# A change to a kernel

A Trainium2 kernel in raw Bass. Each change is traced through the code before it is run; then its result is given, and at the end why.

## The inputs

From the reference program:

~~~python
D_MODEL = 2048
BATCH = 1
SEQ = 512
DEPTH = 1
D_PLE = 256
RMS_EPS = 1e-6
POOL_WINDOWS = (2, 4, 8, 16)
N_POOL_GROUPS = 4
POOL_GROUP_DIM = 128
D_POOL = N_POOL_GROUPS * POOL_GROUP_DIM
N_HEADS = 12
QK_NOPE_DIM = 128
QK_ROPE_DIM = 64
QK_HEAD_DIM = QK_NOPE_DIM + QK_ROPE_DIM
V_HEAD_DIM = 128
Q_LORA_RANK = 512
KV_LORA_RANK = 512
D_ATTN = N_HEADS * V_HEAD_DIM
ROPE_THETA = 10000.0
Q_BLOCK = 128
D_MIX = D_POOL + D_ATTN
D_IN = D_POOL + Q_LORA_RANK + KV_LORA_RANK + QK_ROPE_DIM
PEER_HEADS = 8
PEER_N_KEYS = 128
PEER_N_EXPERTS = PEER_N_KEYS * PEER_N_KEYS
PEER_TOPK = 16
PEER_HALF_DIM = 128
PEER_QUERY_DIM = 2 * PEER_HALF_DIM
PEER_TOKEN_CHUNK = 128
PEER_V_SCALE = 0.5
kernel_name = "hymba_pool_mla_peer_block"
_drawn_inputs = setup_inputs
def setup_inputs(seed: int = 0) -> dict:
    key = jax.random.key(seed)
    ks = jax.random.split(key, 24)
    f32 = jnp.float32
    nrm = lambda k, shape, sc: jax.random.normal(k, shape, f32) * sc
    gain = lambda k, shape: 1.0 + 0.02 * jax.random.normal(k, shape, f32)
    L = DEPTH
    return {
        "x": jax.random.normal(ks[0], (BATCH, SEQ, D_MODEL), f32),
        "p": jax.random.normal(ks[1], (DEPTH, BATCH, SEQ, D_PLE), f32),
        "positions": jnp.broadcast_to(jnp.arange(SEQ, dtype=jnp.int32), (BATCH, SEQ)),
        "mix_norm_g": gain(ks[2], (L, D_MODEL)),
        "w_in": nrm(ks[3], (L, D_MODEL, D_IN), D_MODEL ** -0.5),
        "pool_w": nrm(ks[4], (L, N_POOL_GROUPS, POOL_GROUP_DIM, POOL_GROUP_DIM), POOL_GROUP_DIM ** -0.5),
        "pool_scale": gain(ks[5], (L, D_POOL)),
        "q_norm_g": gain(ks[6], (L, Q_LORA_RANK)),
        "w_uq": nrm(ks[7], (L, Q_LORA_RANK, N_HEADS * QK_HEAD_DIM), Q_LORA_RANK ** -0.5),
        "kv_norm_g": gain(ks[8], (L, KV_LORA_RANK)),
        "w_ukv": nrm(ks[9], (L, KV_LORA_RANK, N_HEADS * (QK_NOPE_DIM + V_HEAD_DIM)), KV_LORA_RANK ** -0.5),
        "w_o": nrm(ks[10], (L, D_MIX, D_MODEL), D_MIX ** -0.5),
        "ffn_norm_g": gain(ks[11], (L, D_MODEL)),
        "peer_wq": nrm(ks[12], (L, D_MODEL, PEER_HEADS * PEER_QUERY_DIM), D_MODEL ** -0.5),
        "peer_sub_keys": nrm(ks[13], (L, PEER_HEADS, 2, PEER_N_KEYS, PEER_HALF_DIM), PEER_HALF_DIM ** -0.5),
        "peer_u": nrm(ks[14], (L, PEER_N_EXPERTS, D_MODEL), D_MODEL ** -0.5),
        "peer_v": nrm(ks[15], (L, PEER_N_EXPERTS, D_MODEL), PEER_V_SCALE),
        "ple_norm_g": gain(ks[16], (L, D_MODEL)),
        "ple_w_gate": nrm(ks[17], (L, D_MODEL, D_MODEL), D_MODEL ** -0.5),
        "ple_w_proj": nrm(ks[18], (L, D_PLE, D_MODEL), D_PLE ** -0.5),
        "final_norm_g": gain(ks[19], (D_MODEL,)),
    }
def setup_inputs(seed=0):
    import zlib
    import numpy as np
    out = dict(_drawn_inputs(seed))
    spreads = {}
    factors = {'pool_scale': 18.488,
     'q_norm_g': 5.738,
     'kv_norm_g': 4.477,
     'ple_norm_g': 64.0,
     'final_norm_g': 8.472,
     'ffn_norm_g': 5.907}
    for name, (base, spread) in spreads.items():
        noise = np.random.default_rng([zlib.crc32(name.encode()), seed]).standard_normal(out[name].shape)
        drawn = base * np.exp(spread * noise) if base else spread * noise
        out[name] = __import__('jax').numpy.asarray(drawn.astype(out[name].dtype))
    for name, factor in factors.items():
        out[name] = (out[name] * factor).astype(out[name].dtype)
    return out
~~~

## The kernel

This version passes the check below. Parts that the changes do not touch are left out, as marked.

~~~python
from contextlib import ExitStack
import concourse.bass as bass
import numpy as np
from concourse import mybir
F32 = mybir.dt.float32
F32R = mybir.dt.float32r
BF16 = mybir.dt.bfloat16
U32 = mybir.dt.uint32
I32 = mybir.dt.int32
ALU = mybir.AluOpType
ACT = mybir.ActivationFunctionType
AX = mybir.AxisListType
P = 128
T = 512
D = 2048
DC = D // P
TC = T // P
EPS = 1e-6
HEADS = 12
LC = 512 // P
# ... lines 21 to 27 left out
TD = 384
TCD = TD // P
# ... lines 30 to 47 left out
U_PROJ = U_PEER + N_PEER
U_GATE = U_PROJ + 2
C_IDENT, C_IOTA, C_MASK, C_DUP = 0, 128, 256, 384
C_GAIN = 512
G_MIX, G_FFN, G_PLE, G_FIN, G_Q, G_KV, G_POOL = (C_GAIN + o for o in (0, 16, 32, 48, 64, 68, 72))
N_GAIN = 76
# ... lines 54 to 62 left out
G_MIX = ROWS // PER_G
def build_block(nc, x_t, p_t, positions, gains, consts, rope_cols, pool_inv, w_in, pool_w, w_head, w_v,
                w_o, w_q, keys, u_t, u_rows, v, w_proj, w_gate, out_t):
    ctx = ExitStack()
    with ctx:
# ... lines 68 to 81 left out
        x2_hi = at("x2_hi", two, [P, TC, DC, P], F32R)
        x2_lo = at("x2_lo", two + 32 * K, [P, TC, DC, P], F32R)
        ident = at("ident", rest, [P, P])
        iota = at("iota", rest + 512, [P, P])
        ones = at("ones", rest + K, [P, P])
        ident_b = at("ident_b", rest + K + 512, [P, P], BF16)
        mask_b = at("mask_b", rest + K + 768, [P, P], BF16)
        gain = at("gain", rest + 2 * K, [P, N_GAIN])
# ... lines 90 to 94 left out
        rinv = at("rinv", rest + 3 * K, [P, T])
        table = at("table", rest + 5 * K, [P, T])
        acc = table
        x_rows = at("x_rows", rest + 7 * K, [P, D])
# ... lines 99 to 113 left out
        l_hi = [at(f"l_hi{i}", two + 16 * K * i, [P, LC, T], F32R) for i in range(2)]
        l_lo = [at(f"l_lo{i}", two + 16 * K * i + 8 * K, [P, LC, T], F32R) for i in range(2)]
        sq_l = at("sq_l", two + 32 * K, [P, LC, T])
        rinv_l = at("rinv_l", two + 42 * K, [P, T])
# ... lines 118 to 162 left out
        row_acc = at("row_acc", one + 35 * K, [P, D])
        row = [at(f"row{i}", o, [P, D]) for i, o in enumerate((two + 24 * K, two + 56 * K, one + 43 * K, one + 51 * K))]
# ... lines 165 to 168 left out
        proj = at("proj", one, [P, DC, T])
        g_pre = at("g_pre", one + 56 * K, [P, T])
        g_sig = at("g_sig", one + 58 * K, [P, T])
        g_mul = at("g_mul", one + 60 * K, [P, T])
        bank = [ctx.enter_context(nc.psum_tensor(f"bank{i}", [P, T], F32)) for i in range(8)]
        def sem(name):
            return ctx.enter_context(nc.semaphore(name))
# ... lines 176 to 190 left out
        stat_sum, stat_var, stat_std, stat_inv = (sem(f"stat_{n}") for n in ("sum", "var", "std", "inv"))
# ... lines 192 to 223 left out
        acc_step = sem("acc_step")
# ... lines 225 to 245 left out
        e_scaled, e_gelu, e_gated, e_hi, e_ready = (
            sem(f"e_{n}") for n in ("scaled", "gelu", "gated", "hi", "ready"))
# ... lines 248 to 250 left out
        row_in = [sem(f"row_in{i}") for i in range(4)]
        row_done = sem("row_done")
        acc_zero = sem("acc_zero")
        dots_gelu, mix_ready = sem("dots_gelu"), sem("mix_ready")
        acc_turned, acc_added = sem("acc_turned"), sem("acc_added")
        p_in = sem("p_in")
        p_hi, p_ready = sem("p_hi"), sem("p_ready")
        x3_hi_ready, x3_ready, h3_sq = (sem(f"x3_{n}") for n in ("hi", "ready", "sq"))
# ... lines 259 to 264 stand in the diff
        ROPE_STEPS = 11
        ACC = DC + 1
        def a_slot(m, par):
            return m if m or not par else GROUP
        def head_block(j):
            return j if j < HEAD_HALF else j - HEAD_HALF + 8
        def chunk(tensor, n):
            if isinstance(n, int):
                return tensor[:, n, :]
            return tensor[:, bass.ds(n, 1), :].rearrange("p a t -> p (a t)")
        def tokens(ap):
            return ap.rearrange("p (t k) -> p t k", k=P)
# ... lines 277 to 290 left out
        def _(sp):
            def load_unit(u, halves, parts=(0, 1)):
                for s in parts:
                    if not isinstance(u, int) or u > 0:
                        sp.wait_ge(lo_ready, 2 * u - 1 + s)
                    dst, src = halves(s)
                    sp.dma_start(dst, src).then_inc(raw_loaded[s], 16)
# ... lines 298 to 303 left out
            sp.dma_start(gain[:, :], gains).then_inc(small_in, 16)
            for i in range(4):
                if i < 2:
                    load_unit(0, packed(w_in, 0), parts=(i,))
                sp.dma_start(h[:, 4 * i:4 * i + 4, :], x_t[:, 4 * i:4 * i + 4, :]).then_inc(x_in[i], 16)
            sp.dma_start(ident[:, :], consts[:, C_IDENT:C_IDENT + P]).then_inc(const_in, 16)
            sp.dma_start(iota[:, :], consts[:, C_IOTA:C_IOTA + P]).then_inc(const_in, 16)
            sp.dma_start(mask_f[:, :], consts[:, C_MASK:C_MASK + P]).then_inc(const_in, 16)
            sp.dma_start(dup[:, :], consts[:, C_DUP:C_DUP + P]).then_inc(const_in, 16)
            sp.dma_start(rope_c[:, :], rope_cols).then_inc(const_in, 16)
            sp.dma_start(p_inv[:, :, :], pool_inv).then_inc(const_in, 16)
            sp.dma_start(pool_wt[:, :, :], pool_w).then_inc(const_in, 16)
            sp.dma_start(pos_i[:, :], positions.to_broadcast([P, T])).then_inc(const_in, 16)
            with sp.Fori(1, N_IN) as n:
# ... lines 318 to 324 left out
            sp.wait_ge(pool_mixed, 4)
            for i in range(4):
                sp.dma_start(h[:, 4 * i:4 * i + 4, :], x_t[:, 4 * i:4 * i + 4, :]).then_inc(x_again, 16)
            sp.wait_ge(zeros_made, 1)
            for n in range(2, HEADS):
                load_unit(n + U_HEAD, head_w(n))
                if n - 2 < 2 * PUT_TB:
                    b, half = divmod(n - 2, 2)
                    sp.dma_start(g_dram[b, :, 64 * half:64 * half + 64, :],
                                 zeros[:, :].rearrange("p (i t) -> p i t", t=TB)).then_inc(zeros_stored, 16)
            with sp.Fori(0, DC) as n:
                load_unit(n + U_WO, packed(w_o, n))
            load_unit(U_WQ, packed(w_q, 0))
            sp.wait_ge(weights_used, U_WQ)
            sp.dma_start(k_all[:, :, :], keys).then_inc(keys_in, 16)
            load_unit(U_WQ + 1, packed(w_q, 1))
            with sp.Fori(1, PH) as i:
# ... lines 342 to 346 left out
            def store_block(b, s):
                sp.wait_ge(g_out, (TB // OH) * 2 * (b + 1))
                sp.dma_start(g_dram[b + PUT_TB], g_blk[s][:, :, :]).then_inc(g_stored[s], 16)
            with sp.Fori(0, ONE_TB // 2 - 2) as b2:
# ... lines 351 to 358 left out
            for s in range(2):
                sp.wait_ge(g_stored[s], 16 * (ONE_TB // 2))
            sp.wait_ge(gates_put, 16 * TOPK * PH)
            sp.wait_ge(spill_stored, 16 * N_GROUPS)
            def load_g(g, par):
                sp.dma_start(g_tile[par][:, :, :, :],
                             g_dram[:, :, bass.ds(g * GROUP, GROUP), :].rearrange("b j i t -> j b i t")
                             ).then_inc(g_in[par], 16)
                sp.dma_start(h_pre[par][:, :], h_dram[g]).then_inc(h_in[par], 16)
            def peer_group(g, par, first=False, last=False):
# ... lines 369 to 374 left out
                elif not last:
                    sp.wait_ge(e_gated, GROUP * g)
# ... lines 377 to 383 left out
            with sp.Fori(1, N_GROUPS // 2 - 1) as g2:
                peer_group(2 * g2, 0)
                peer_group(2 * g2 + 1, 1)
            peer_group(N_GROUPS - 2, 0)
            sp.wait_ge(row_done, 2 * ROWS)
            sp.dma_start(pt[:, :, :], p_t).then_inc(p_in, 16)
            peer_group(N_GROUPS - 1, 1, last=True)
            for n in range(2):
# ... lines 392 to 400 stand in the diff
            def passes(out, blk, slot, m_hi, m_lo, first, last):
                pe.matmul(out, w_hi[slot][:, blk, :], m_hi, start=first, stop=False)
                pe.matmul(out, w_hi[slot][:, blk, :], m_lo, start=False, stop=False)
                return pe.matmul(out, w_lo[slot][:, blk, :], m_hi, start=False, stop=last)
            def half_in(u, s):
                pe.wait_ge(lo_ready, 2 * u + 1 + s)
            def unit(u, slot, out, x_hi, x_lo, before=None, quarter_done=None):
                for b in range(16):
                    if b % 8 == 0:
                        half_in(u, b // 8)
                    if before:
                        before(b)
                    mm = passes(out, b, slot, x_hi(b), x_lo(b), b == 0, b == 15)
                    if b == 15:
                        mm.then_inc(weights_used, 1)
# ... lines 416 to 423 left out
            def unit_x1(u, slot, k, **more):
                unit(u, slot, bank[k][:, :], all_x1(x1_hi), all_x1(x1_lo), **more)
            def unit_x2(u, slot, k, **more):
                unit(u, slot, tokens(bank[k][:, :]), all_x2(x2_hi), all_x2(x2_lo), **more)
            def unit_dense(u, slot, k, **more):
                unit(u, slot, tokens(bank[k][:, 0:TD]), dense_x2(x2_hi), dense_x2(x2_lo), **more)
# ... lines 430 to 434 left out
            def x_sum(quarter):
                if quarter == 1:
                    pe.wait_ge(pool_step, DC - 1)
                    pe.matmul(bank[7][:, :], ones[:, :], x_acc[:, :], start=True, stop=True).then_inc(stat_sum, 1)
            unit_x1(1, 1, 1, quarter_done=x_sum)
            with pe.Fori(1, 3) as i:
                in_unit(2 * i, 0)
                in_unit(2 * i + 1, 1)
            def latent_sum(i):
                pe.wait_ge(lat_sq, i + 1)
                pe.wait_ge(stat_var, i + 1)
                for c in range(LC):
                    mm = pe.matmul(bank[7][:, :], ones[:, :], sq_l[:, c, :], start=(c == 0), stop=(c == LC - 1))
                mm.then_inc(stat_sum, 1)
            latent_sum(0)
            with pe.Fori(0, 2) as i:
# ... lines 451 to 458 left out
            def project(part, u, slot, out, lat):
                for c in range(LC):
                    blk = head_block(LC * part + c)
                    if blk % 8 == 0:
                        half_in(u, blk // 8)
                    mm = passes(out[:, :], blk, slot, l_hi[lat][:, c, :], l_lo[lat][:, c, :], c == 0, c == LC - 1)
                mm.then_inc((q_done, r_done, weights_used)[part], 1)
            def scores(hd):
                pe.wait_ge(act_proj, 2 * hd + 2)
                pe.wait_ge(dve_proj, hd + 1)
                for t in range(TC):
                    n = (t + 1) * P
                    ts = slice(t * P, n)
# ... lines 472 to 476 left out
            def turn_probs(hd, t):
# ... lines 478 to 483 left out
                for c in range(t + 1):
                    mm = pe.transpose(out[:, c * P:(c + 1) * P], prob[:, t * (t + 1) // 2 + c, :], ident[:, :])
                mm.then_inc(turned, 1)
            def mix_head(hd, par):
# ... lines 488 to 490 left out
                for c in range(TC):
                    mm = pe.matmul(bank[6][:, c * P:T], v_h[par][:, c, :], prob_t[:, c, c * P:T],
                                   start=(c == 0), stop=(c == TC - 1))
                mm.then_inc(mixed, 1)
# ... lines 495 to 508 left out
            pe.wait_ge(lat_ready, 2 * LC)
# ... lines 510 to 515 left out
            def values(n):
                slot = (U_V + n) % 2
                for t in range(TC):
                    ts = slice(t * P, (t + 1) * P)
# ... lines 520 to 524 left out
                    for c in range(LC):
                        if t == 0 and c % 2 == 0:
                            half_in(U_V + n, c // 2)
# ... lines 528 to 531 left out
                        mm = pe.matmul(out, l_lo[1][:, c, ts], hi_c, start=False, stop=(c == LC - 1))
                    mm.then_inc(v_made if t < TC - 1 else weights_used, 1)
# ... lines 534 to 545 left out
            with pe.Fori(0, (HEADS - 2) // 2) as i:
# ... lines 547 to 560 left out
            with pe.Fori(1, DC // 2) as i:
# ... lines 562 to 564 left out
            def key_scores(n, k):
                pe.wait_ge(q_ready, n + 1)
                for t in range(TC):
                    mm = pe.matmul(bank[2 + k][:, t * P:(t + 1) * P], q_f[k][:, t * P:(t + 1) * P],
                                   chunk(k_all, n), start=True, stop=True)
                mm.then_inc(s_done, 1)
            pe.wait_ge(x2_ready, DC)
            unit_x2(U_WQ, U_WQ % 2, 0)
            pe.wait_ge(acc_step, ACC)
            pe.matmul(bank[7][:, :], ones[:, :], acc[:, :], start=True, stop=True).then_inc(stat_sum, 1)
# ... lines 575 to 591 left out
            with pe.Fori(2, PH) as hd:
# ... lines 593 to 595 left out
            def sparse_rows(i):
                if i >= 2:
                    pe.wait_ge(rows_out, i - 1)
                for j in range(4):
                    out = bank[6 + i % 2][:, j * P:(j + 1) * P]
                    pe.matmul(out, x2_hi[:, TCD, 4 * i + j, :], ident_r[:, :], start=True, stop=False)
                    mm = pe.matmul(out, x2_lo[:, TCD, 4 * i + j, :], ident_r[:, :], start=False, stop=True)
                mm.then_inc(rows_made, 1)
# ... lines 604 to 611 left out
            pe.matmul(bank[2][:, 0:2], rinv[:, TD:T], ident[:, 0:2], start=True, stop=True).then_inc(col_made, 1)
# ... lines 613 to 617 left out
            for i in range(3):
                for t in range(1, TCD):
                    mm = pe.transpose(bank[i][:, t * P:(t + 1) * P],
                                      sel[i][:, t, :, :].rearrange("p h k -> p (h k)"), ident[:, :])
                mm.then_inc(hk_turned, 1)
            for e in range(6, ALONE):
                alone(e)
            def g_group(q, s, first=False):
                pe.wait_ge(oh_g, q + 1)
                for half in range(2):
# ... lines 628 to 630 left out
                    for t in range(4):
                        o = 4 * half + t
                        mm = pe.matmul(out[:, t * P:(t + 1) * P], one_ij[s][:, 1, o, :], one_g[s][:, o, :],
                                       start=True, stop=True)
                    mm.then_inc(g_done, 1)
# ... lines 636 to 640 left out
            def turn_acc(i):
                if i >= 2:
                    pe.wait_ge(acc_added, i - 1)
                for j in range(4):
                    c = 4 * i + j
                    mm = pe.transpose(bank[6 + i % 2][:, j * P:(j + 1) * P], row_acc[:, c * P:(c + 1) * P], ident[:, :])
                mm.then_inc(acc_turned, 1)
            g_block(0, 0)
            g_block(1, 1)
            with pe.Fori(1, ONE_TB // 2 - 1) as b2:
# ... lines 651 to 658 left out
            def second_product(g, par, q, u, slot, first=False):
                if q == 0:
                    pe.wait_ge(e_ready, GROUP * g + GROUP)
                half_in(u, 0)
                half_in(u, 1)
                for c in range(4):
                    if not (first and q == 0):
                        pe.wait_ge(v_added, 16 * g + 4 * q - 3 + c)
                    for m in range(GROUP):
                        a = a_slot(m, par)
                        mm = passes(bank[2 + c][:, 0:TD], 4 * m + c, slot, a_hi[a][:, :], a_lo[a][:, :],
                                    m == 0, m == GROUP - 1)
                    mm.then_inc(v_done if c < 3 else weights_used, 1)
# ... lines 672 to 685 left out
            with pe.Fori(1, N_GROUPS // 2 - 1) as g2:
# ... lines 687 to 691 left out
            for n in range(DC):
                u, b = U_PROJ + n // 8, n % 8 * 2
                if n % 4 == 0:
                    half_in(u, n // 4 % 2)
# ... lines 696 to 698 left out
                    pe.wait_ge(v_added, 16 * N_GROUPS - 5 + n)
                for c in range(2):
                    mm = passes(bank[n % 4][:, :], b + c, u % 2, pt_hi[:, c, :], pt_lo[:, c, :], c == 0, c == 1)
                mm.then_inc(weights_used if n % 8 == 7 else proj_done, 1)
            pe.wait_ge(x3_ready, DC)
            pe.wait_ge(act_proj_out, DC // 2)
            pe.wait_ge(dve_proj_out, DC // 2)
            unit_x2(U_GATE, U_GATE % 2, 0)
# ... lines 707 to 718 stand in the diff
                for s in halves:
                    act.wait_ge(raw_loaded[s], 16 * u + 16)
                    if s == 0 and not (isinstance(u, int) and u < 2):
                        act.wait_ge(weights_used, u - 1)
                    act.activation(w_hi[slot][:, 8 * s:8 * s + n, :], raw[s][:, 0:n, :], ACT.Copy)\
                       .then_inc(hi_ready, 1)
            def alone():
# ... lines 726 to 732 stand in the diff
                    hi(0, 0, halves=(i,))
                act.wait_ge(x_in[i], 16)
                for c in range(4 * i, 4 * i + 4):
                    act.activation(x1_hi[:, c, :], h[:, c, :], ACT.Copy, scale=gain[:, c:c + 1])\
                       .then_inc(x1_hi_ready, 1)
                if i == 3:
                    hi(1, 1)
                for c in range(4 * i, 4 * i + 4):
# ... lines 741 to 747 stand in the diff
            def latent_sq(i):
                act.wait_ge(in_out, 4 * i + 4)
                act.activation(sq_l[:, :, :], z[:, 4 * i:4 * i + 4, :], ACT.Square).then_inc(lat_sq, 1)
            def latent_hi(i):
                for c in range(LC):
                    act.wait_ge(lat_norm, 4 * i + c + 1)
# ... lines 754 to 767 stand in the diff
            act.activation(key_r[:, :], bank[6][:, :], ACT.Copy).then_inc(key_ready, 1)
            hi(U_HEAD0, U_HEAD0 % 2, n=HEAD_HALF)
            def head_q(hd):
                act.wait_ge(q_done, hd + 1)
                act.activation(q_n[:, :], bank[0][:, :], ACT.Copy, scale=SCALE).then_inc(act_proj, 1)
            def head_k(u):
                act.wait_ge(weights_used, u + 1)
# ... lines 775 to 791 left out
            def head(hd, slot, n=HEAD_HALF):
                u = hd + U_HEAD
                hi(u + 1, 1 - slot, n=n)
# ... lines 795 to 800 left out
            hi(U_V, U_V % 2)
            head_q(0)
            head_k(U_HEAD0)
            for n in range(1, N_V):
                hi(U_V + n, (U_V + n) % 2)
            for g in range(4):
                act.wait_ge(pool_mixed, g + 1)
                act.activation(x1_hi[:, g, :], bank[6 + g % 2][:, :], ACT.Copy,
                               scale=gain[:, G_POOL - C_GAIN + g:G_POOL - C_GAIN + g + 1]).then_inc(pool_hi, 1)
            hi(U_HEAD + 1, (U_HEAD + 1) % 2, n=HEAD_HALF)
            head_exp(0)
            with act.Fori(0, (HEADS - 2) // 2) as i:
# ... lines 813 to 818 left out
            def residual_out(n, k):
                hi(n + U_WO + 1, (U_WO + 1 + k) % 2)
                alone()
                act.wait_ge(h_ready, n + 1)
                act.activation(chunk2(x2_hi, n), tokens(chunk(h, n)), ACT.Copy,
                               scale=gain[:, bass.ds(n + G_FFN - C_GAIN, 1)])\
                   .then_inc(x2_hi_ready, 1)
                if not isinstance(n, int):
                    alone()
                    act.wait_ge(acc_step, n)
                act.activation(bank[2 + k][:, :], chunk(h, n), ACT.Square).then_inc(h_sq, 1)
            residual_out(0, 0)
            residual_out(1, 1)
            with act.Fori(1, DC // 2) as i:
# ... lines 833 to 839 left out
                act.wait_ge(gate_in, hd + 1)
                act.activation(b_exp[:, :, :], b_exp[:, :, :], ACT.Exp).then_inc(gate_exp, 1)
            def spill(n, k, u):
                if not isinstance(n, int) or n >= 1:
                    alone()
                    act.wait_ge(spill_stored, 16 * n)
                act.wait_ge(weights_used, u + 1)
                act.activation(h_out[:, :], bank[4 + k][:, 0:TD], ACT.Copy).then_inc(spill_out, 1)
# ... lines 848 to 854 stand in the diff
                u = 4 * i + U_WQ - 2
                hi(u + 1, (U_WQ + 1) % 2)
                score_out(2 * i - 1, 1)
                hi(u + 2, U_WQ % 2)
                spill(2 * i - 2, 0, u + 1)
                hi(u + 3, (U_WQ + 1) % 2)
                score_out(2 * i, 0)
                hi(u + 4, U_WQ % 2)
# ... lines 863 to 865 left out
            with act.Fori(2, PH) as i:
# ... lines 867 to 872 left out
            for e in range(ALONE):
                hi(U_ALONE + e + 1, (U_ALONE + e + 1) % 2)
# ... lines 875 to 894 left out
            def g_block(b, s, last=False):
                g_evict(b, s, 0)
                hi(b + U_BLOCK + 1, (U_BLOCK + 1 + s) % 2, halves=(0,))
                g_evict(b, s, 1)
                hi(b + U_BLOCK + 1, (U_BLOCK + 1 + s) % 2, halves=(1,))
# ... lines 900 to 905 left out
            with act.Fori(1, ONE_TB // 2 - 1) as b2:
# ... lines 907 to 921 left out
            def third_hi(c):
                act.wait_ge(v_added, 16 * (N_GROUPS - 1) + c + 1)
                act.wait_ge(acc_added, c // 4 + 1)
                act.activation(x2_hi[:, :, c, :], tokens(h[:, c, :]), ACT.Copy,
                               scale=gain[:, G_PLE - C_GAIN + c:G_PLE - C_GAIN + c + 1]).then_inc(x3_hi_ready, 1)
                if c >= 2:
                    act.wait_ge(acc_step, ACC + c)
                act.activation(sq_h[c % 2][:, :], h[:, c, :], ACT.Square).then_inc(h3_sq, 1)
            def peer_group(g, par, first=False, last=False):
                p = g * GROUP + 1
                if first:
                    hi(peer_unit(g, 1), peer_slot(1, par))
                    act.wait_ge(g_done, 2 * (TB // OH) * ONE_TB)
                    gelu(0)
                    hi(peer_unit(g, 2), peer_slot(2, par))
                    gated_hi(0, a_slot(0, par))
                    activate(p, a_slot(1, par))
                else:
                    hi(peer_unit(g, 1), peer_slot(1, par))
                    activate(p, a_slot(1, par))
                    hi(peer_unit(g, 2), peer_slot(2, par))
                activate(p + 1, a_slot(3, par))
                activate(p + 2, a_slot(2, par))
                if not last:
                    hi(peer_unit(g, 3), peer_slot(3, par))
                    activate(p + 3, a_slot(0, 1 - par))
                for q in range(4):
                    k = 4 + q - (1 if last else 0)
                    hi(peer_unit(g, k), peer_slot(k, par))
# ... lines 951 to 955 left out
            with act.Fori(1, G_DOT // 2) as g2:
# ... lines 957 to 960 left out
            with act.Fori(G_DOT // 2, N_GROUPS // 2 - 1) as g2:
# ... lines 962 to 965 left out
            for c in range(2):
                act.activation(pt_hi[:, c, :], pt[:, c, :], ACT.Copy).then_inc(p_hi, 1)
            peer_group(N_GROUPS - 1, 1, last=True)
            hi(U_PROJ + 1, (U_PROJ + 1) % 2)
            for n in range(0, DC, 2):
                if n == 8:
                    hi(U_GATE, U_GATE % 2)
# ... lines 973 to 979 stand in the diff
                act.wait_ge(gate_pre, n + 1)
                act.activation(g_sig[:, :], g_pre[:, :], ACT.Sigmoid).then_inc(gate_sig, 1)
                alone()
                act.wait_ge(h_end, n + 1)
                act.activation(bank[2 + k][:, :], chunk(h, n), ACT.Square).then_inc(end_sq, 1)
            act.wait_ge(gate_pre, 1)
# ... lines 986 to 996 stand in the diff
                for s in halves:
                    dve.wait_ge(hi_ready, 2 * u + s + 1)
# ... lines 999 to 1009 stand in the diff
                if c % 4 == 0 and c < 8:
                    lo(0, 0, halves=(c // 4,))
                dve.wait_ge(x1_hi_ready, c + 1)
                dve.scalar_tensor_tensor(x1_lo[:, c, :], h[:, c, :], gain[:, c:c + 1],
                                         x1_hi[:, c, :].bitcast(F32), ALU.mult, ALU.subtract).then_inc(x1_ready, 1)
            lo(1, 1)
            dve.wait_ge(const_in, 16 * 8)
            dve.tensor_copy(ident_b[:, :], ident[:, :]).then_inc(consts_done, 1)
# ... lines 1018 to 1029 left out
            rope_do(dve.tensor_copy(ang[:, :], pos_i[:, :]))
            rope_do(dve.tensor_scalar(ang[:, :], ang[:, :], rope_c[:, 0:1], None, ALU.mult))
            rope_do(dve.tensor_scalar(turn[:, :], ang[:, :], 1 / two_pi, magic, ALU.mult, ALU.add))
            rope_do(dve.tensor_scalar(turn[:, :], turn[:, :], -magic, None, ALU.add))
            for c in (c1, c2, c3):
                rope_do(dve.scalar_tensor_tensor(ang[:, :], turn[:, :], -c, ang[:, :], ALU.mult, ALU.add))
            rope_do(dve.tensor_scalar(ang[:, :], ang[:, :], rope_c[:, 1:2], None, ALU.add))
            rope_do(dve.tensor_scalar(turn[:, :], ang[:, :], float(np.float32(np.pi)), -two_pi, ALU.is_gt, ALU.mult))
# ... lines 1038 to 1049 stand in the diff
                                             rinv_l[:, :], ALU.mult, ALU.mult).then_inc(lat_norm, 1)
                for c in range(LC):
                    dve.wait_ge(lat_hi, 4 * i + c + 1)
                    dve.tensor_tensor(l_lo[i][:, c, :], z[:, 4 * i + c, :], l_hi[i][:, c, :].bitcast(F32),
                                      ALU.subtract).then_inc(lat_ready, 1)
            in_evict(0, 0)
            with dve.Fori(0, 2) as i:
                lo(2 * i + 2, 0)
# ... lines 1058 to 1063 left out
            with dve.Fori(0, 2) as i:
# ... lines 1065 to 1070 left out
            dve.tensor_tensor(key_p[:, :], z[:, 8, :], table[:, :], ALU.mult).then_inc(key_turned, 1)
# ... lines 1072 to 1078 left out
            def head_rv(hd):
                dve.wait_ge(r_done, hd + 1)
                dve.scalar_tensor_tensor(q_r[:, :], bank[1][:, :], SCALE, table[:, :], ALU.mult, ALU.mult)\
# ... lines 1082 to 1098 left out
            def head_softmax(hd):
# ... lines 1100 to 1104 left out
                dve.reciprocal(row_inv[:, :], row_sum[:, :]).then_inc(sum_inv, 1)
                dve.wait_ge(sum_inv, hd + 1)
                for t in range(TC):
                    a = t * (t + 1) // 2
                    pt_ = prob[:, a:a + t + 1, :]
                    dve.tensor_scalar(pt_, pt_, row_inv[:, t:t + 1], None, ALU.mult).then_inc(prob_ready, 1)
# ... lines 1111 to 1115 left out
            for g in range(4):
                dve.wait_ge(pool_hi, g + 1)
                dve.scalar_tensor_tensor(x1_lo[:, g, :], bank[6 + g % 2][:, :],
                                         gain[:, G_POOL - C_GAIN + g:G_POOL - C_GAIN + g + 1],
                                         x1_hi[:, g, :].bitcast(F32), ALU.mult, ALU.subtract).then_inc(y_ready, 1)
# ... lines 1121 to 1130 left out
            with dve.Fori(0, (HEADS - 2) // 2) as i:
# ... lines 1132 to 1137 left out
            def acc_clear():
                dve.memset(acc[:, :], 0.0).then_inc(acc_step, 1)
            def acc_add(a, n, b, squares):
                dve.wait_ge(squares, n + 1)
                dve.wait_ge(acc_step, ACC * a + n + 1)
                dve.tensor_tensor(acc[:, :], acc[:, :], bank[b][:, :], ALU.add).then_inc(acc_step, 1)
            acc_clear()
            dve.wait_ge(x_again, 64)
            with dve.Fori(0, DC // 2) as i:
                for k in range(2):
# ... lines 1148 to 1150 left out
                    dve.tensor_tensor(chunk(h, n), bank[k][:, :], chunk(h, n), ALU.add).then_inc(h_ready, 1)
                    dve.wait_ge(x2_hi_ready, n + 1)
                    dve.scalar_tensor_tensor(chunk2(x2_lo, n), tokens(chunk(h, n)),
                                             gain[:, bass.ds(n + G_FFN - C_GAIN, 1)],
                                             chunk2(x2_hi, n).bitcast(F32), ALU.mult, ALU.subtract)\
# ... lines 1156 to 1170 left out
            def query_out(n, k, u):
                dve.wait_ge(weights_used, u + 1)
                dve.tensor_tensor(q_f[k][:, :], bank[k][:, :], rinv[:, :], ALU.mult).then_inc(q_ready, 1)
# ... lines 1174 to 1192 left out
            def best_pairs(step):
                step(dve.tensor_tensor(cand[:, :, :, :],
                                       t_v[0][:, :, :].unsqueeze(3).to_broadcast([P, TC, TOPK, TOPK]),
                                       t_v[1][:, :, :].unsqueeze(2).to_broadcast([P, TC, TOPK, TOPK]), ALU.add),
                     max_next=True)
                top16(step, b_v, b_pos, cand[:, :, :, :].rearrange("p t a b -> p t (a b)"), cand_cut, TOPK * TOPK)
            def keys_and_gates(step, hd):
# ... lines 1200 to 1209 left out
                for p in range(2):
                    ins = dve.tensor_tensor(
                        picked[p][:, :, :].rearrange("p (t k) m -> p t k m", t=TC),
                        pick[p][:, :, :].rearrange("p (t k) m -> p t k m", t=TC),
                        t_if[p][:, :, :].unsqueeze(2).to_broadcast([P, TC, TOPK, TOPK]), ALU.mult)
                step(ins)
                dve.wait_ge(gate_exp, hd + 1)
                step(dve.tensor_reduce(b_sum[:, :], b_exp[:, :, :], AX.X, ALU.add))
                step(dve.reciprocal(b_inv[:, :], b_sum[:, :]))
# ... lines 1219 to 1226 left out
                for p in range(2):
                    dve.tensor_reduce(chosen(p), picked[p][:, :, :].rearrange("p (t k) m -> p t k m", t=TC),
                                      AX.X, ALU.add)
                dve.tensor_tensor(of_head(put_gate), b_exp[:, 0, :], b_inv[:, 0:1].to_broadcast([P, TOPK]), ALU.mult)
                step(dve.tensor_tensor(chosen(2), b_exp[:, :, :], b_inv[:, :].unsqueeze(2).to_broadcast([P, TC, TOPK]),
                                       ALU.mult))
                i_of, j_of = chosen(0), chosen(1)
                dve.scalar_tensor_tensor(of_head(expert), i_of[:, TCD, :], float(NK), j_of[:, TCD, :], ALU.mult, ALU.add)
                dve.scalar_tensor_tensor(pair_e[:, 0, :], j_of[:, 0, :], float(NK * TB),
                                         rope_c[:, 2:3].to_broadcast([P, TOPK]), ALU.mult, ALU.add)
# ... lines 1237 to 1243 stand in the diff
            with dve.Fori(1, PH) as i:
                u = 4 * i + U_WQ - 2
                step, k = step_by_step(PER_TOPK * (i - 1))
                lo(u + 1, (U_WQ + 1) % 2)
                half_topk(step, 2 * i - 2, 0)
                query_out(2 * i, 0, u)
                lo(u + 2, U_WQ % 2)
                half_topk(step, 2 * i - 1, 1)
# ... lines 1252 to 1272 left out
            def row_dot(k, b, loads):
                dve.wait_ge(row_in[b], 16 * loads)
                dve.scalar_tensor_tensor(row[b][:, :], row[b][:, :], 1.0, x_rows[:, :], ALU.mult, ALU.mult,
                                         accum_out=column(dots, k)).then_inc(row_done, 1)
            def row_mix(k, b, loads):
                dve.wait_ge(row_in[b], 16 * loads)
                dve.wait_ge(row_done, k + ROWS)
                dve.scalar_tensor_tensor(row_acc[:, :], row[b][:, :], column(mix, k), row_acc[:, :],
                                         ALU.mult, ALU.add).then_inc(row_done, 1)
# ... lines 1282 to 1288 left out
            def one_hots(q, s, first=False):
# ... lines 1290 to 1296 left out
                dve.tensor_tensor(one_g[s][:, :, :], one_ij[s][:, 0, :, :],
                                  hk_t[:, 2, bass.ds(OH * q + P, OH)].unsqueeze(2).to_broadcast([P, OH, NK]), ALU.mult)\
# ... lines 1299 to 1313 left out
            def scale(j, m, par, n, u=None, b=None):
# ... lines 1315 to 1320 left out
                dve.tensor_tensor(h_s[:, :], scores[:, 0:TD], rinv[:, 0:TD], ALU.mult).then_inc(e_scaled, 1)
            def gate(j, m, par, n):
                dve.wait_ge(e_gelu, j + 1)
                dve.wait_ge(g_in[par], 16 * n + 16)
                dve.tensor_tensor(h_a[:, :].rearrange("p (b t) -> p b t", t=TB),
                                  h_g[:, :].rearrange("p (b t) -> p b t", t=TB), g_tile[par][:, :, m, :], ALU.mult)\
# ... lines 1327 to 1334 left out
            def add_acc(i):
                dve.wait_ge(acc_turned, i + 1)
                hc = h[:, 4 * i:4 * i + 4, TD:T]
                dve.tensor_tensor(hc, tokens(bank[6 + i % 2][:, :]), hc, ALU.add).then_inc(acc_added, 1)
            def peer_group(g, g2, par, first=False, last=False, rows=lambda s: None, turn=False):
# ... lines 1340 to 1371 left out
                for q in range(4):
                    k = 3 + q - (1 if last else 0)
                    lo(peer_unit(g, k + 1), peer_slot(k + 1, par), halves=(0,))
                    for c in range(4):
# ... lines 1376 to 1380 left out
                        dve.tensor_tensor(hc, bank[2 + c][:, 0:TD], hc, ALU.add).then_inc(v_added, 1)
# ... lines 1382 to 1389 left out
            def third_lo(c):
                dve.wait_ge(x3_hi_ready, c + 1)
                dve.scalar_tensor_tensor(x2_lo[:, :, c, :], tokens(h[:, c, :]),
                                         gain[:, G_PLE - C_GAIN + c:G_PLE - C_GAIN + c + 1],
                                         x2_hi[:, :, c, :].bitcast(F32), ALU.mult, ALU.subtract).then_inc(x3_ready, 1)
# ... lines 1395 to 1403 left out
            with dve.Fori(1, G_DOT // 2) as g2:
# ... lines 1405 to 1408 left out
            dve.tensor_tensor(mix[:, :], mix[:, :], gate_rows[:, :], ALU.mult).then_inc(mix_ready, 1)
            dve.wait_ge(mix_ready, 1)
            with dve.Fori(G_DOT // 2, N_GROUPS // 2 - 1) as g2:
# ... lines 1412 to 1418 left out
            peer_group(N_GROUPS - 1, N_GROUPS // 2 - 1, 1, last=True)
            lo(U_PROJ + 1, (U_PROJ + 1) % 2)
            for n in range(1, DC, 2):
                if n == 9:
                    lo(U_GATE, U_GATE % 2)
                if n % 8 == 7:
                    dve.wait_ge(weights_used, U_PROJ + n // 8 + 1)
                else:
# ... lines 1427 to 1433 stand in the diff
                    lo(n + U_GATE + 1, (U_GATE + 1 + k) % 2)
                dve.wait_ge(weights_used, n + U_GATE + 1)
                dve.tensor_tensor(g_pre[:, :], bank[k][:, :], rinv[:, :], ALU.mult).then_inc(gate_pre, 1)
                dve.wait_ge(gate_sig, n + 1)
                dve.tensor_tensor(g_mul[:, :], g_sig[:, :], chunk(proj, n), ALU.mult).then_inc(gate_mul, 1)
                dve.wait_ge(gate_mul, n + 1)
# ... lines 1440 to 1454 stand in the diff
            for c in range(1, DC):
                pool.wait_ge(sq_ready, c + 1)
                if c > 1:
                    pool.wait_ge(pool_step, c - 1)
                pool.tensor_tensor(x_acc[:, :], sq_x[:, 0, :] if c == 1 else x_acc[:, :], sq_x[:, c, :], ALU.add)\
                    .then_inc(pool_step, 1)
            steps = [0]
            def win_do(ins):
# ... lines 1463 to 1465 left out
            for g, w in enumerate(WINDOWS):
# ... lines 1467 to 1470 left out
                for e in range(g + 1):
                    s = 2 ** e
                    win_do(pool.tensor_tensor(win[i][:, s:T], src[:, s:T], src[:, 0:T - s], ALU.add))
                    win_do(pool.tensor_copy(win[i][:, 0:s], src[:, 0:s]))
                    src, i = win[i][:, :], 1 - i
                win_do(pool.tensor_scalar(win[i][:, w:T], src[:, w:T], 1.0 / w, None, ALU.mult))
                win_do(pool.tensor_tensor(win[i][:, 0:w], src[:, 0:w], p_inv[:, g, 0:w], ALU.mult))
# ... lines 1478 to 1484 left out
            with pool.Fori(1, HEADS // 2) as i:
# ... lines 1486 to 1488 left out
            def put_gate_of(hd, k):
# ... lines 1490 to 1493 left out
                pool.indirect_dma_start(g_dram.rearrange("b j i t -> (b j i t)").unsqueeze(1),
                                        bass.IndirectOffsetOnAxis(ap=cell[:, hd, k:k + 1], axis=0),
                                        put_gate[:, hd, k:k + 1], None, compute_op=ALU.add)\
# ... lines 1497 to 1530 left out
            for c in range(DC):
                pool.wait_ge(h3_sq, c + 1)
                pool.wait_ge(acc_step, ACC + c + 1)
                pool.tensor_tensor(acc[:, :], acc[:, :], sq_h[c % 2][:, :], ALU.add).then_inc(acc_step, 1)
def _units(w, rows, cols):
    return np.ascontiguousarray(w.reshape(rows, P, cols, P).transpose(2, 1, 0, 3))
# ... lines 1537 to 1553 left out
def kernel(x, p, positions, mix_norm_g, w_in, pool_w, pool_scale, q_norm_g, w_uq, kv_norm_g, w_ukv, w_o,
# ... lines 1555 to 1561 left out
    uq = a(w_uq)[0].reshape(LC, P, HEADS, QK)
    ukv = a(w_ukv)[0].reshape(LC, P, HEADS, 2 * P)
    head = np.concatenate([uq[..., :P], uq[..., P:][..., turn], ukv[..., :P]], 0)
    arrays = {
# ... lines 1566 to 1576 left out
        "w_v": ukv[..., P:].reshape(LC, P, N_V, 4, P).transpose(2, 1, 0, 3, 4).reshape(N_V, P, 16, P),
# ... lines 1578 to 1590 left out
    out = nc.dram_tensor("out_t", (P, DC, T), F32, kind="ExternalOutput").ap()
    build_block(nc, **aps, out_t=out)
    got = run_bass_kernel_spmd(nc, [{f"in_{n}": v for n, v in arrays.items()}], core_ids=[0])
    return got.results[0]["out_t"].transpose(2, 1, 0).reshape(1, T, D)
~~~

## The check

Each version is built for the chip and then run in the instruction-level simulator with its race detector on. The run must end, and the outputs must be finite and agree with the reference within bounds. A version can fail by a data race, a semaphore race, a deadlock, NaN or inf, wrong values, a read of memory that it has not written, or a refusal by the build. The simulator fills memory that was never written with NaN and refuses most reads of bytes that still belong to an earlier tile.

## Change 1, to the kernel above

~~~diff
--- before.py
+++ after.py
@@ -259,6 +259,7 @@
         proj_done, act_proj_out, dve_proj_out = sem("proj_done"), sem("act_proj_out"), sem("dve_proj_out")
         gate_pre, gate_sig, gate_mul, h_end = (sem(f"gate_{n}") for n in ("pre", "sig", "mul", "end"))
         end_sq = sem("end_sq")
+        part_done = sem("part_done")
         fin_ready = sem("fin_ready")
         out_stored = sem("out_stored")
         PER_TOPK = 22
@@ -392,9 +393,11 @@
                 load_unit(U_PROJ + n, packed(w_proj, n))
             with sp.Fori(0, DC) as n:
                 load_unit(n + U_GATE, packed(w_gate, n))
-            for i in range(DC // 2):
-                sp.wait_ge(fin_ready, 2 * i + 2)
-                sp.dma_start(out_t[:, 2 * i:2 * i + 2, :], proj[:, 2 * i:2 * i + 2, :]).then_inc(out_stored, 16)
+            for part in range(2):
+                cols = slice(part * T // 2, (part + 1) * T // 2)
+                for i in range(DC // 4):
+                    sp.wait_ge(fin_ready, DC * part + 4 * i + 4)
+                    sp.dma_start(out_t[:, 4 * i:4 * i + 4, cols], proj[:, 4 * i:4 * i + 4, cols]).then_inc(out_stored, 16)
             sp.wait_ge(out_stored, 16 * (DC // 2))
         @block.tensor
         def _(pe):
@@ -707,12 +710,31 @@
             pe.wait_ge(acc_step, 2 * ACC)
             pe.matmul(bank[7][:, :], ones[:, :], acc[:, :], start=True, stop=True).then_inc(stat_sum, 1)
             unit_x2(U_GATE + 1, (U_GATE + 1) % 2, 1)
-            with pe.Fori(1, DC // 2) as i:
+            with pe.Fori(1, DC // 2 - 1) as i:
                 for k in range(2):
                     pe.wait_ge(gate_pre, 2 * i + k - 1)
                     unit_x2(2 * i + k + U_GATE, (U_GATE + k) % 2, k)
-            pe.wait_ge(acc_step, 3 * ACC)
-            pe.matmul(bank[7][:, :], ones[:, :], acc[:, :], start=True, stop=True).then_inc(stat_sum, 1)
+            def last_units(part, k):
+                u = U_GATE + DC - 2 + k
+                cols, pieces = slice(part * T // 2, (part + 1) * T // 2), slice(part * TC // 2, (part + 1) * TC // 2)
+                if part == 0:
+                    pe.wait_ge(gate_pre, DC - 3 + k)
+                for b in range(16):
+                    if part == 0 and b % 8 == 0:
+                        half_in(u, b // 8)
+                    mm = passes(tokens(bank[k][:, cols]), b, u % 2, x2_hi[:, pieces, b, :], x2_lo[:, pieces, b, :],
+                                b == 0, b == 15)
+                mm.then_inc(part_done, 1)
+            def end_sum(part):
+                cols = slice(part * T // 2, (part + 1) * T // 2)
+                pe.wait_ge(acc_step, 2 * ACC + DC - 1 + 2 + 2 * part)
+                pe.matmul(bank[7][:, cols], ones[:, :], acc[:, cols], start=True, stop=True).then_inc(stat_sum, 1)
+            last_units(0, 0)
+            last_units(0, 1)
+            last_units(1, 0)
+            end_sum(0)
+            last_units(1, 1)
+            end_sum(1)
         @block.scalar
         def _(act):
             def hi(u, slot, halves=(0, 1), n=8):
@@ -726,7 +748,7 @@
                 act.wait_ge(small_in, 16)
             def std(k, buf):
                 act.wait_ge(stat_var, k + 1)
-                act.activation(buf[:, :], buf[:, :], ACT.Sqrt).then_inc(stat_std, 1)
+                act.activation(buf, buf, ACT.Sqrt).then_inc(stat_std, 1)
             act.wait_ge(small_in, 16)
             for i in range(4):
                 if i < 2:
@@ -741,7 +763,7 @@
                     act.activation(sq_x[:, c, :], h[:, c, :], ACT.Square).then_inc(sq_ready, 1)
             act.wait_ge(rope_step, ROPE_STEPS)
             act.activation(table[:, :], ang[:, :], ACT.Sin).then_inc(rope_sin, 1)
-            std(0, rinv)
+            std(0, rinv[:, :])
             with act.Fori(0, 2) as i:
                 hi(2 * i + 2, 0)
                 hi(2 * i + 3, 1)
@@ -754,14 +776,14 @@
                     act.activation(l_hi[i][:, c, :], z[:, 4 * i + c, :], ACT.Copy).then_inc(lat_hi, 1)
             hi(6, 0)
             latent_sq(0)
-            std(1, rinv_l)
+            std(1, rinv_l[:, :])
             latent_hi(0)
             with act.Fori(0, 2) as i:
                 hi(2 * i + 7, 1)
                 hi(2 * i + 8, 0)
             latent_sq(1)
             hi(11, 1)
-            std(2, rinv_l)
+            std(2, rinv_l[:, :])
             latent_hi(1)
             hi(12, 0)
             act.wait_ge(key_sum, 1)
@@ -848,7 +870,7 @@
                 act.wait_ge(spill_out, n + 1)
                 act.dma_start(h_dram[n], h_out[:, :]).then_inc(spill_stored, 16)
             hi(U_WQ + 1, (U_WQ + 1) % 2)
-            std(3, rinv)
+            std(3, rinv[:, :])
             hi(U_WQ + 2, U_WQ % 2)
             score_out(0, 0)
             def choice(i):
@@ -973,7 +995,7 @@
                 act.wait_ge(proj_done, n + 1 - n // 8)
                 act.activation(proj[:, n, :], bank[n % 4][:, :], ACT.Copy).then_inc(act_proj_out, 1)
             hi(U_GATE + 1, (U_GATE + 1) % 2)
-            std(4, rinv)
+            std(4, rinv[:, :])
             def gate_out(n, k, more=True):
                 if more:
                     hi(n + U_GATE + 1, (U_GATE + 1 + k) % 2)
@@ -986,11 +1008,23 @@
             act.activation(g_sig[:, :], g_pre[:, :], ACT.Sigmoid).then_inc(gate_sig, 1)
             act.wait_ge(h_end, 1)
             act.activation(bank[2][:, :], h[:, 0, :], ACT.Square).then_inc(end_sq, 1)
-            with act.Fori(0, (DC - 2) // 2) as i:
+            with act.Fori(0, (DC - 4) // 2) as i:
                 gate_out(2 * i + 1, 1)
                 gate_out(2 * i + 2, 0)
-            gate_out(DC - 1, 1, more=False)
-            std(5, rinv)
+            gate_out(DC - 3, 1)
+            hi(U_GATE + DC - 1, (U_GATE + DC - 1) % 2)
+            def last_out(part, k):
+                n, cols = DC - 2 + 2 * part + k, slice(part * T // 2, (part + 1) * T // 2)
+                act.wait_ge(gate_pre, n + 1)
+                act.activation(g_sig[:, cols], g_pre[:, cols], ACT.Sigmoid).then_inc(gate_sig, 1)
+                act.wait_ge(h_end, n + 1)
+                act.activation(bank[2 + k][:, cols], h[:, DC - 2 + k, cols], ACT.Square).then_inc(end_sq, 1)
+            last_out(0, 0)
+            last_out(0, 1)
+            last_out(1, 0)
+            std(5, rinv[:, 0:T // 2])
+            last_out(1, 1)
+            std(6, rinv[:, T // 2:T])
         @block.vector
         def _(dve):
             def lo(u, slot, halves=(0, 1), n=8):
@@ -999,11 +1033,11 @@
                     dve.tensor_tensor(w_lo[slot][:, 8 * s:8 * s + n, :], raw[s][:, 0:n, :],
                                       w_hi[slot][:, 8 * s:8 * s + n, :].bitcast(F32), ALU.subtract)\
                        .then_inc(lo_ready, 1)
-            def inverse(k, buf, n):
+            def inverse(k, buf, n, cols=slice(0, T)):
                 dve.wait_ge(stat_sum, k + 1)
-                dve.tensor_scalar(buf[:, :], bank[7][:, :], 1.0 / n, EPS, ALU.mult, ALU.add).then_inc(stat_var, 1)
+                dve.tensor_scalar(buf, bank[7][:, cols], 1.0 / n, EPS, ALU.mult, ALU.add).then_inc(stat_var, 1)
                 dve.wait_ge(stat_std, k + 1)
-                dve.reciprocal(buf[:, :], buf[:, :]).then_inc(stat_inv, 1)
+                dve.reciprocal(buf, buf).then_inc(stat_inv, 1)
                 dve.wait_ge(stat_inv, k + 1)
             dve.memset(ones[:, :], 1.0).then_inc(consts_done, 1)
             for c in range(DC):
@@ -1038,12 +1072,12 @@
             rope_do(dve.tensor_tensor(ang[:, :], ang[:, :], turn[:, :], ALU.add))
             rope_do(dve.tensor_scalar(ang[:, :], ang[:, :], 3.1415925, -3.1415925, ALU.min, ALU.max))
             assert rope[0] == ROPE_STEPS
-            inverse(0, rinv, D)
+            inverse(0, rinv[:, :], D)
             def in_evict(u, slot):
                 dve.wait_ge(weights_used, u + 1)
                 dve.tensor_tensor(chunk(z, u), bank[slot][:, :], rinv[:, :], ALU.mult).then_inc(in_out, 1)
             def latent(i):
-                inverse(i + 1, rinv_l, LC * P)
+                inverse(i + 1, rinv_l[:, :], LC * P)
                 for c in range(LC):
                     zc = z[:, 4 * i + c, :]
                     dve.scalar_tensor_tensor(zc, zc, gain[:, G_Q - C_GAIN + 4 * i + c:G_Q - C_GAIN + 4 * i + c + 1],
@@ -1237,7 +1271,7 @@
                 step(dve.tensor_scalar(pair_e[:, 1, :], i_of[:, 0, :], float(TB), None, ALU.mult))
                 step(dve.tensor_tensor(of_head(cell), pair_e[:, 0, :], pair_e[:, 1, :], ALU.add))
             lo(U_WQ + 1, (U_WQ + 1) % 2)
-            inverse(3, rinv, D)
+            inverse(3, rinv[:, :], D)
             query_out(0, 0, U_WQ)
             lo(U_WQ + 2, U_WQ % 2)
             query_out(1, 1, U_WQ + 1)
@@ -1427,7 +1461,7 @@
                     dve.wait_ge(proj_done, n + 1 - n // 8)
                 dve.tensor_copy(proj[:, n, :], bank[n % 4][:, :]).then_inc(dve_proj_out, 1)
             lo(U_GATE + 1, (U_GATE + 1) % 2)
-            inverse(4, rinv, D)
+            inverse(4, rinv[:, :], D)
             acc_clear()
             def gate_out(n, k, more=True):
                 if more:
@@ -1440,15 +1474,35 @@
                 dve.tensor_tensor(chunk(h, n), chunk(h, n), g_mul[:, :], ALU.add).then_inc(h_end, 1)
                 acc_add(2, n, 2 + k, end_sq)
             gate_out(0, 0, more=False)
-            with dve.Fori(0, (DC - 2) // 2) as i:
+            with dve.Fori(0, (DC - 4) // 2) as i:
                 gate_out(2 * i + 1, 1)
                 gate_out(2 * i + 2, 0)
-            gate_out(DC - 1, 1, more=False)
-            inverse(5, rinv, D)
-            for c in range(DC):
-                dve.scalar_tensor_tensor(proj[:, c, :], h[:, c, :],
-                                         gain[:, G_FIN - C_GAIN + c:G_FIN - C_GAIN + c + 1], rinv[:, :],
-                                         ALU.mult, ALU.mult).then_inc(fin_ready, 1)
+            gate_out(DC - 3, 1)
+            lo(U_GATE + DC - 1, (U_GATE + DC - 1) % 2)
+            def last_out(part, k):
+                c, n, cols = DC - 2 + k, DC - 2 + 2 * part + k, slice(part * T // 2, (part + 1) * T // 2)
+                dve.wait_ge(part_done, 2 * part + k + 1)
+                dve.tensor_tensor(g_pre[:, cols], bank[k][:, cols], rinv[:, cols], ALU.mult).then_inc(gate_pre, 1)
+                dve.wait_ge(gate_sig, n + 1)
+                dve.tensor_tensor(g_mul[:, cols], g_sig[:, cols], proj[:, c, cols], ALU.mult).then_inc(gate_mul, 1)
+                dve.wait_ge(gate_mul, n + 1)
+                dve.tensor_tensor(h[:, c, cols], h[:, c, cols], g_mul[:, cols], ALU.add).then_inc(h_end, 1)
+                dve.wait_ge(end_sq, n + 1)
+                dve.wait_ge(acc_step, ACC * 2 + n + 1)
+                dve.tensor_tensor(acc[:, cols], acc[:, cols], bank[2 + k][:, cols], ALU.add).then_inc(acc_step, 1)
+            def final(part):
+                cols = slice(part * T // 2, (part + 1) * T // 2)
+                inverse(5 + part, rinv[:, cols], D, cols)
+                for c in range(DC):
+                    dve.scalar_tensor_tensor(proj[:, c, cols], h[:, c, cols],
+                                             gain[:, G_FIN - C_GAIN + c:G_FIN - C_GAIN + c + 1], rinv[:, cols],
+                                             ALU.mult, ALU.mult).then_inc(fin_ready, 1)
+            last_out(0, 0)
+            last_out(0, 1)
+            last_out(1, 0)
+            final(0)
+            last_out(1, 1)
+            final(1)
         @block.gpsimd
         def _(pool):
             pool.memset(zeros[:, :], 0.0).then_inc(zeros_made, 1)
~~~

### Trace

1. Hunks in diff order.
- New semaphore `part_done`.
- SP stores: eight DMAs, each four chunks by one 256-column half, waiting on `fin_ready`, counting `out_stored`.
- PE: the gate loop is cut to `Fori(1, 7)`. `last_units(part, k)` does units 14 and 15 in token halves into `bank[0]`/`bank[1]`, and `end_sum(part)` writes half of `bank[7]`.
- ACT: `std` takes an AP, with all calls altered to suit. The gate loop is cut to six trips, then `gate_out(13)`, an extra `hi`, four `last_out` calls, and `std(5)`/`std(6)` on halves of `rinv`.
- DVE: `inverse` takes an AP and `cols`. The gate loop is cut, then an extra `lo`, four `last_out` calls and `final(0)`/`final(1)`.

2. Shape and operand check. For part 1, `cols` is 256:512 and `pieces` is 2:4. `tokens(bank[k][:, cols])` is [128, 2, 128], and `x2_hi[:, pieces, b, :]` is also [128, 2, 128]. The output is 256 fp32 columns, inside one 2 KiB bank. The DVE reads have one PSUM input each (`bank[k]` with `rinv`, `bank[2 + k]` with `acc`), which is legal. The AP callers pass `rinv[:, :]` or `rinv_l[:, :]`, and the default `cols` is the full width, so the earlier five uses are unchanged.

3. Is every gate unit still produced once? PE does units 0 and 1 outside the loop; trips i=1..6 do 2..13; `last_units` does 14 and 15. ACT does chunk 0 separately, then loop trips 0..5 do n=1..12, then `gate_out(13)`. That last call issues `hi(U_GATE + 14)`, and the added line issues `hi(U_GATE + 15)`. DVE matches: `gate_out(0)`, 1..12, 13 with `lo(U_GATE + 14)`, then `lo(U_GATE + 15)`. All units are covered.

4. Does a missing `weights_used` increment stall anyone? The last increment comes from unit 13, giving `U_GATE + 14`. `hi(U_GATE + 15)` waits for `u - 1` = `U_GATE + 14`, which is met, and that wait also frees the slot of unit 13. DVE `gate_out(13)` waits for `n + U_GATE + 1` = `U_GATE + 14`, also met. The later readers wait on `part_done`: 2*part+k+1 gives 1, 2, 3, 4, the exact order of the PE calls. No later unit overwrites either weight slot, so part 1 may reuse them without a fresh `half_in`.

5. `acc_step`, with ACC=17. Before the gate phase it is 34; `acc_clear` makes it 35; chunks 0..13 bring it to 49. `last_out` numbers n=14, 15, 16, 17 and waits `34 + n + 1` = 49, 50, 51, 52, ending at 53. `end_sum(0)` waits 34+15+2 = 51, after both part-0 adds. `end_sum(1)` waits 53, after both part-1 adds. The third add may run beside `end_sum(0)`, but it touches `acc[:, 256:512]` while the matmul reads `acc[:, 0:256]`; those SBUF bytes are disjoint.

6. Is there a cycle? PE order: (0,0), (0,1), (1,0), sum 0, (1,1), sum 1. DVE order: (0,0), (0,1), (1,0), final 0, (1,1), final 1. ACT order: the same four with `std(5)` before (1,1) and `std(6)` last. `stat_sum` was 5 and becomes 6 and 7; `inverse(5)` and `inverse(6)` wait for 6 and 7. `std(5)` and `std(6)` wait `stat_var` 6 and 7. Each wait points backwards in this shared order, so no deadlock appears.

7. Buffers shared by the halves. `final(0)` overwrites `rinv[:, 0:256]` and `proj[:, c, 0:256]`. The later `last_out(1, 1)` reads `rinv[:, 256:512]` and `proj[:, 15, 256:512]`, so its operands survive. `final(0)` reads `h[:, c, 0:256]`; both halves 14 and 15 of part 0 passed through `end_sq`, which ACT raises only after `h_end`. `g_pre` is rewritten for n+1 only after DVE has waited `gate_sig` n+1, so the sigmoid has consumed the old value.

8. Stores: `fin_ready` thresholds are 4, 8, 12, 16, then 20, 24, 28, 32. Each covers the four chunks sent. Eight DMAs of 16 reach 128 = `16 * (DC // 2)`. The two halves write disjoint parts of `out_t`, and together all of it.

9. `bank[2]` and `bank[3]`. ACT writes `bank[2]` for n=16 after `h_end` 17. DVE raised that after its n=15 add, whose wait `acc_step` 50 proves that the n=14 read of `bank[2]` finished. For n=17, the n=16 add waited for 51, so the n=15 read of `bank[3]` finished. Both whole banks are ordered.

10. `bank[7]`. DVE reads columns 0:256 in `inverse(5)`. PE writes columns 256:512 only after `acc_step` 53, which DVE raises in `last_out(1, 1)`, after `final(0)` with its `stat_std` and `stat_inv` round trips. Ordered.

11. `bank[1]`. The part-0 read is DVE `last_out(0, 1)`. PE `last_units(1, 1)` has no wait of its own, but `end_sum(0)` before it waits for 51, which DVE raises after that read and the `gate_sig` round trip. Ordered.

12. `bank[0]`. The part-0 reader is `dve.tensor_tensor(g_pre[:, cols], bank[k][:, cols], ...)`, released by `part_done` 1 and raising `gate_pre` to 15. The next PE writer of this bank is `last_units(1, 0)`. Does anything make it wait for `gate_pre` 15? `if part == 0: pe.wait_ge(gate_pre, DC - 3 + k)` gives 13 for (0,0) and 14 for (0,1), then nothing for part 1. The `half_in` waits in (0,1) need `lo_ready` for unit 15, and DVE issues that `lo` before `last_out(0, 0)`. `end_sum(0)`, which would have ordered it, comes after. So no path runs from this DVE read to the PE write.

13. Do the disjoint columns rescue step 12? The read covers 0:256 and the write covers 256:512, all 128 partitions, so the bytes differ. The Trainium skill's PSUM page says a PE write and a DVE read in one bank and quadrant collide even at disjoint columns, and asks for semaphores by bank and quadrant. In likely timing, `last_units(0, 1)` puts 48 matmuls of 256 columns between, several microseconds, while the read is short; that separates them in practice but establishes no order. A byte-based detector would let it through; a bank-based one would not.

14. Weighing: counts, stores, slots, values and waits all close. The one open place is `bank[0]`: `last_units(1, 0)` against the `g_pre` read of `last_out(0, 0)`, an unordered same-bank pair. It is independent of values, and the remaining doubt is whether the check judges by bank order or by bytes and actual overlap. The forecast is a data race on the PSUM bank, with a pass as the serious alternative.

Verdict before the run: it fails with a data race (chance of passing: 40 in 100).

### Result

The version failed with a data race.

~~~text
PsumBankConflict: PSUM bank conflict (core 0): PE WRITE(bank0) and the earlier DVE READ(bank0) both use PSUM bank 0, partitions 0-31, and nothing orders them: the earlier instruction is DVE instruction #3019 and engine PE is only synchronized with DVE instructions through #3018.
Prior Instruction I-12002 : DVE TensorTensor wait:S[part_done]>=1 out=[dt.float32@g_pre_175_set:[[512, 128], [1, 256]]] in=[dt.float32@bank0_set:[[512, 128], [1, 256]], dt.float32@rinv_72_set:[[512, 128], [1, 256]]] op=AluOpType.mult  update:S[gate_pre]++1
Current Instruction I-7109 :  PE Matmult out=[dt.float32@bank0_set+256:[[512, 128], [1, 256]]] in=[dt.float32r@x2_hi_59_set+4096:[[8192, 128], [2048, 2], [1, 128]], dt.float32r@w_hi0_51_set:[[2048, 128], [1, 128]]] start_tensor_calc=True stop_tensor_calc=False tile_size=(128, 128) tile_position=(0, 0) 
~~~

## Trying a fix

Step 12 found this fault: DVE #3019, I-12002, is `last_out(0, 0)` reading `bank0`; PE I-7109, at `bank0_set+256`, opens `last_units(1, 0)`. The `part == 0` guard set it off. The repair supplies `gate_pre` 15 before that write; waiting in `last_units` also covers bank 1.

~~~diff
--- before.py
+++ after.py
@@ -718,6 +718,5 @@
                 u = U_GATE + DC - 2 + k
                 cols, pieces = slice(part * T // 2, (part + 1) * T // 2), slice(part * TC // 2, (part + 1) * TC // 2)
-                if part == 0:
-                    pe.wait_ge(gate_pre, DC - 3 + k)
+                pe.wait_ge(gate_pre, DC - 3 + 2 * part + k)
                 for b in range(16):
                     if part == 0 and b % 8 == 0:
~~~

The thresholds become 13, 14, 15 and 16, each raised by the last DVE read of the bank about to be written. `gate_pre` 15 needs only `part_done` 1, and 16 needs `part_done` 2 plus ACT and DVE work that precedes part 1, so no cycle forms. All `gate_pre` increments come from DVE in order. Banks 2, 3 and 7 are ordered already, so a hidden second fault is a small risk. Chance of passing: 93 in 100.

The patched version passed the check.

The run confirms that a wait for `gate_pre` 15 before `last_units(1, 0)` orders the pair, and that 13 to 16 close no cycle; the patched version was not run on a chip. It cures the fault and keeps both halves. For `last_units(1, 1)` the wait for 16 adds nothing to `end_sum(0)`'s 51. PE gives up starting (1, 0) beside that read. A wait placed just before the `last_units(1, 0)` call would do as well.

## Why change 1 failed

The rule comes from the message and from the Trainium skill's PSUM page: two engines on one bank and quadrant must be ordered, even at disjoint columns. Before the change, `pe.wait_ge(gate_pre, 2 * i + k - 1)` preceded every reuse of a gate bank in the loop.

On a chip the skill page reports error 1004 and bad reads if the accesses overlap. The 48 matmuls of `last_units(0, 1)` between them make overlap unlikely but do not forbid it (not run).

The trace in hindsight. The forecast was right. Step 12 decided it, and step 13 supplied the bank rule for disjoint columns. Recounted: 16 blocks times 3 passes is 48 matmuls; `acc_step` runs 49 to 53; `end_sum` waits 51 and 53. The remark in step 13 that the gap "separates them in practice" is an estimate, not run. The result settles the doubt left in step 14: the check judges by bank and by order, not by bytes or actual overlap. The patched version passed with that one wait changed, so the check found no second fault behind the first; that agrees with the orderings traced in steps 9 to 11.

To carry over. When a unit's output is split into column halves of one PSUM bank, check that the second half's first matmul is ordered after the other engine's read of the first half, by its own wait or by an earlier one that implies it, because disjoint columns of one bank and quadrant still conflict.
